# A change to a kernel

A Trainium2 kernel in Tile. Each change is traced through the code before it is run; then its result is given, and at the end why.

## The inputs

From the reference program:

~~~python
D_MODEL = 1024
BATCH = 1
SEQ = 512
DEPTH = 2
N_A_LAYERS = DEPTH // 2
N_B_LAYERS = DEPTH - N_A_LAYERS
M_EXPAND = 2
M_D_INNER = M_EXPAND * D_MODEL
M_HEADDIM = 64
M_HEADS = M_D_INNER // M_HEADDIM
M_GROUPS = 4
M_D_STATE = 128
M_D_CONV = 4
M_CHUNK = 128
M_CONV_DIM = M_D_INNER + 2 * M_GROUPS * M_D_STATE
M_IN_DIM = 2 * M_D_INNER + 2 * M_GROUPS * M_D_STATE + M_HEADS
SB_HEAD_DIM = 64
SB_HEADS = D_MODEL // SB_HEAD_DIM
SB_WIDTH = SB_HEADS * SB_HEAD_DIM
SB_BLOCK = 128
EPS = 1e-6
DEPTH_2 = 1
CHUNK = 64
PLE_DIM = 256
A_HEADS = 4
A_DK = 128
A_DV = 128
A_WIDTH = A_HEADS * A_DV
B_HEADS = 8
B_HD = 64
B_WIDTH = B_HEADS * B_HD
B_LEFT_CHUNKS = 8
B_BAND = (B_LEFT_CHUNKS + 1) * CHUNK
MAX_REL = 128
N_REL = 2 * MAX_REL + 1
D_FF = ((8 * D_MODEL // 3 + 255) // 256) * 256
IN_SIZES = (A_HEADS * A_DK, A_HEADS * A_DK, A_WIDTH, A_WIDTH,
            B_WIDTH, B_WIDTH, B_WIDTH,
            D_MODEL, D_MODEL)
D_IN = sum(IN_SIZES)
_drawn_inputs = setup_inputs
def setup_inputs(seed=0):
    out = dict(first_inputs(seed))
    for name, value in second_inputs(seed + 1).items():
        if name != "x":
            out[name + "_2"] = value
    return out
def setup_inputs(seed=0):
    import zlib
    import numpy as np
    out = dict(_drawn_inputs(seed))
    spreads = {}
    factors = {'ada_b': 4.221,
     'm_conv_b': 8.0,
     'm_d': 2.723,
     'm_norm_g': 3.727,
     'kv_ada_b': 8.0,
     'kv_norm_g': 7.299,
     'norm_mix_g_2': 7.525,
     'hgrn_onorm_g_2': 8.0,
     'attn_qnorm_g_2': 8.0,
     'attn_knorm_g_2': 8.0,
     'attn_rel_bias_2': 6.792,
     'norm_ffn_g_2': 7.11,
     'norm_ple_g_2': 64.0,
     'p_2': 3.873,
     'w_ple_gate_2': 5.779,
     'w_ple_proj_2': 3.864}
    for name, (base, spread) in spreads.items():
        noise = np.random.default_rng([zlib.crc32(name.encode()), seed]).standard_normal(out[name].shape)
        drawn = base * np.exp(spread * noise) if base else spread * noise
        out[name] = __import__('jax').numpy.asarray(drawn.astype(out[name].dtype))
    for name, factor in factors.items():
        out[name] = (out[name] * factor).astype(out[name].dtype)
    return out
~~~

## The kernel

This version passes the check below. Parts that the changes do not touch are left out, as marked.

~~~python
from contextlib import ExitStack
import numpy as np
import concourse.bass as bass
import concourse.tile as tile
from concourse import mybir
from concourse._compat import with_exitstack
from concourse.masks import make_identity
F32 = mybir.dt.float32
F32R = mybir.dt.float32r
BF16 = mybir.dt.bfloat16
AF = mybir.ActivationFunctionType
ALU = mybir.AluOpType
AX = mybir.AxisListType
PSUM = bass.MemoryType.PSUM
DRAM = bass.MemoryType.DRAM
P = 128
T = 512
NT = T // P
D = 1024
KD = D // P
EPS = 1e-6
NEG = -1.0e30
PAR = [
# ... lines 24 to 28 left out
PCOL = {}
# ... lines 30 to 33 left out
NPAR = _c
@with_exitstack
def tile_kernel(ctx: ExitStack, tc: tile.TileContext, a: dict, taps: dict = None):
# ... lines 37 to 39 left out
    def maker(pool):
        def mk(shape, dt=F32, tag=None, bufs=None):
            cnt[0] += 1
            kw = {} if bufs is None else {"bufs": bufs}
            return pool.tile(list(shape), dt, tag=tag, name=f"{tag}_{cnt[0]}", **kw)
        return mk
    con = maker(ctx.enter_context(tc.tile_pool(name="con", bufs=1)))
    wpl = maker(ctx.enter_context(tc.tile_pool(name="wpl", bufs=2)))
    slot = maker(ctx.enter_context(tc.tile_pool(name="slot", bufs=NSLOT)))
    sm = maker(ctx.enter_context(tc.tile_pool(name="sm", bufs=2)))
    psm = maker(ctx.enter_context(tc.tile_pool(name="psm", bufs=4, space=PSUM)))
    psx = maker(ctx.enter_context(tc.tile_pool(name="psx", bufs=4, space=PSUM)))
    dr = maker(ctx.enter_context(tc.tile_pool(name="dr", bufs=1, space=DRAM)))
    V, A_, G, TE = nc.vector, nc.scalar, nc.gpsimd, nc.tensor
    def S(dt=F32):
        return slot([P, T], dt, tag="s")
    def MM():
        return psm([P, T], F32, tag="mm")
    def PX():
        return psx([P, T], F32, tag="px")
    def tap(name, tiles):
        if name in taps:
            for j, t in enumerate(tiles):
                nc.sync.dma_start(taps[name][j * P:(j + 1) * P, :], t)
    ident = con([P, P], F32, "ident")
    make_identity(nc, ident)
    ones = con([P, P], F32, "ones")
# ... lines 67 to 71 left out
    G.affine_select(out=up, in_=up, pattern=[[1, P]], compare_op=ALU.is_ge, fill=0.0,
                    base=0, channel_multiplier=-1)
# ... lines 74 to 77 left out
    V.tensor_copy(identb, ident)
    negm = con([P, P], BF16, "negm")
    G.memset(negm, 0.0)
    G.affine_select(out=negm, in_=negm, pattern=[[-1, P]], compare_op=ALU.is_gt, fill=NEG,
                    base=0, channel_multiplier=1)
    par = con([P, NPAR], F32, "par")
    nc.sync.dma_start(par, a["par"])
    def pc(name, j=0, n=1):
        return par[:, PCOL[name] + j:PCOL[name] + j + n]
    def load_panel(ap, kn):
        raw = wpl([P, 2048], F32, tag="raw")
        nc.sync.dma_start(raw[:, :kn], ap)
        return raw
    def split_panel(ap, kn):
        raw = load_panel(ap, kn)
        hi = wpl([P, 2048], F32R, tag="hi")
        lo = wpl([P, 2048], F32R, tag="lo")
        A_.copy(hi[:, :kn], raw[:, :kn])
        V.tensor_tensor(lo[:, :kn], raw[:, :kn], hi[:, :kn].bitcast(F32), ALU.subtract)
        return hi, lo
    def mm3(out, wh, wl, xh, xl, start, stop):
        TE.matmul(out, wh, xh, start=start, stop=False)
        TE.matmul(out, wh, xl, start=False, stop=False)
        TE.matmul(out, wl, xh, start=False, stop=stop)
    def fm(name, blocks, xs, consume, kt=8, nw=256):
        w = a[name]
        KB = w.shape[1]
        for nb in blocks:
            ps = None
            for kb in range(KB):
                hi, lo = split_panel(w[nb, kb], kt * nw)
                if ps is None:
                    ps = [MM() for _ in range(nw // P)]
                for n in range(nw // P):
                    for k in range(kt):
                        kk = kb * kt + k
                        o = k * nw + n * P
                        mm3(ps[n], hi[:, o:o + P], lo[:, o:o + P], xs[kk][0], xs[kk][1],
                            kk == 0, kk == KB * kt - 1)
                    if kb == KB - 1:
                        consume(nb * (nw // P) + n, ps[n])
    def tm(name, nb, xs, consume):
        w = a[name]
        KB = w.shape[1]
        ps = None
        for kb in range(KB):
            hi, lo = split_panel(w[nb, kb], 2048)
            if ps is None:
                ps = [MM() for _ in range(NT)]
            for t in range(NT):
                for k in range(4):
                    kk = kb * 4 + k
                    sl = slice(t * P, (t + 1) * P)
                    wh, wl = hi[:, k * T:(k + 1) * T], lo[:, k * T:(k + 1) * T]
                    xh, xl = xs[kk]
                    TE.matmul(ps[t], xh[:, sl], wh, start=kk == 0, stop=False)
                    TE.matmul(ps[t], xh[:, sl], wl, start=False, stop=False)
                    TE.matmul(ps[t], xl[:, sl], wh, start=False, stop=kk == 4 * KB - 1)
                if kb == KB - 1:
                    consume(t, ps[t])
    def split(x):
        hi, lo = S(F32R), S(F32R)
        A_.copy(hi, x)
        V.tensor_tensor(lo, x, hi.bitcast(F32), ALU.subtract)
        return hi, lo
    def rsqrt_cols(ssq, n, width, pre=None):
        v = sm([P, 64], F32, tag="st_v")[:, :width]
        if pre is None:
            V.tensor_scalar(v, ssq, 1.0 / n, EPS, ALU.mult, ALU.add)
        else:
            V.tensor_tensor(v, ssq, pre, ALU.mult)
            V.tensor_scalar(v, v, 1.0 / n, EPS, ALU.mult, ALU.add)
        r = sm([P, 64], F32, tag="st_r")[:, :width]
        t = sm([P, 64], F32, tag="st_t")[:, :width]
        A_.activation(t, v, AF.Sqrt)
        V.reciprocal(r, t)
        V.tensor_tensor(t, r, r, ALU.mult)
        V.scalar_tensor_tensor(t, t, -0.5, v, ALU.mult, ALU.mult)
        V.scalar_tensor_tensor(r, t, 1.5, r, ALU.add, ALU.mult)
        return r
    def col_sums(ps_cols, acc):
        for t in range(NT):
            TE.matmul(ps_cols[:, t:t + 1], acc[:, t * P:(t + 1) * P], ones[:, 0:1],
                      start=True, stop=True)
    def rows(r):
        dg = S()
        for t in range(NT):
            V.tensor_scalar(dg[:, t * P:(t + 1) * P], ident, r[:, t:t + 1], None, ALU.mult)
        ps = PX()
        TE.matmul(ps, ones, dg, start=True, stop=True)
        return ps
    def sq_acc(tiles, scale=None):
        acc = S()
        for j, x in enumerate(tiles):
            kw = {} if scale is None else {"scale": scale[j]}
            if j == 0:
                A_.activation(acc, x, AF.Square, **kw)
            else:
                s = S()
                A_.activation(s, x, AF.Square, **kw)
                V.tensor_tensor(acc, acc, s, ALU.add)
        return acc
    def rms_rows(tiles):
        acc = sq_acc(tiles)
        pst = PX()
        col_sums(pst, acc)
        r = rsqrt_cols(pst[:, 0:NT], D, NT)
        return rows(r)
    ct = con([P, KD], F32, "ct")
    cth = con([P, KD], F32, "cth")
    A_.activation(cth, pc("c", 0, 8), AF.Tanh, scale=0.5)
    V.tensor_scalar(cth, cth, 0.5, 0.5, ALU.mult, ALU.add)
    V.tensor_tensor(ct, cth, pc("c", 0, 8), ALU.mult)
    ada = con([P, 64], F32, "ada")
    def ada_block(nb):
        acc = S()
        for kb in range(2):
            raw = load_panel(a["w_ada"][nb, kb], 2048)
            for k in range(4):
                kk = kb * 4 + k
                w = raw[:, k * T:(k + 1) * T]
                if kk == 0:
                    V.tensor_scalar(acc, w, ct[:, 0:1], None, ALU.mult)
                else:
                    V.scalar_tensor_tensor(acc, w, ct[:, kk:kk + 1], acc, ALU.mult, ALU.add)
        ps = PX()
        col_sums(ps, acc)
        j = nb * 4
        if j < 24:
            b = pc("ada_b", j, 4)
        elif j < 40:
            b = pc("kv_ada_b", j - 24, 4)
        else:
            b = pc("ada_b", 24 + j - 40, 4)
        V.tensor_tensor(ada[:, j:j + 4], ps[:, 0:4], b, ALU.add)
    xT = []
    for k in range(KD):
        t = S()
        nc.sync.dma_start(t, a["xT"][k * P:(k + 1) * P, :])
        xT.append(t)
    pd = dr([D, T], F32, tag="pd")
    ph = []
    for k in range(2):
        t = S()
        nc.sync.dma_start(t, a["pT"][k * P:(k + 1) * P, :])
        ph.append(split(t))
    def ple_out(j, ps):
        s = S()
        A_.copy(s, ps)
        nc.sync.dma_start(pd[j * P:(j + 1) * P, :], s)
    for nb in range(2, 4):
        ada_block(nb)
    for nb in range(0, 2):
        ada_block(nb)
    def fm_small(name, xs, consume):
        w = a[name]
        KT = len(xs)
        nw = 2048 // KT
        for nb in range(w.shape[0]):
            hi, lo = split_panel(w[nb, 0], 2048)
            for n in range(nw // P):
                ps = MM()
                for k in range(KT):
                    o = k * nw + n * P
                    mm3(ps, hi[:, o:o + P], lo[:, o:o + P], xs[k][0], xs[k][1],
                        k == 0, k == KT - 1)
                consume(nb * (nw // P) + n, ps)
    fm_small("w_ple_proj", ph, ple_out)
    def gain(name, j0, scale0, tag):
        t = con([P, KD], F32, tag)
        V.scalar_tensor_tensor(t, ada[:, scale0:scale0 + KD], 1.0, pc(name, j0, KD), ALU.add, ALU.mult)
        return t
    g0 = gain("norm_g", 0, 8, "g0")
    rb = rms_rows(xT)
    h = []
    for k in range(KD):
        t = S()
        V.tensor_tensor(t, xT[k], rb, ALU.mult)
        V.tensor_scalar(t, t, g0[:, k:k + 1], ada[:, k:k + 1], ALU.mult, ALU.add)
        h.append(split(t))
    cw = con([P, 96], F32, "cw")
    V.tensor_scalar(cw, pc("m_conv_w", 0, 96), 0.5, None, ALU.mult)
    cb = con([P, 24], F32, "cb")
    V.tensor_scalar(cb, pc("m_conv_b", 0, 24), 0.5, None, ALU.mult)
    NH = 32
    dtp = MM()
    hi, lo = split_panel(a["w_dt"][0, 0], 1024)
    for k in range(KD):
        mm3(dtp, hi[:, k * P:(k + 1) * P], lo[:, k * P:(k + 1) * P], h[k][0], h[k][1],
            k == 0, k == KD - 1)
    hp = con([NH, 4], F32, "hp")
    nc.sync.dma_start(hp[:, 0:2], a["hp"])
    A_.activation(hp[:, 2:3], hp[:, 1:2], AF.Exp)
    V.tensor_scalar(hp[:, 2:3], hp[:, 2:3], -1.0, None, ALU.mult)
    z = S()[:NH]
    V.tensor_scalar(z, dtp[:NH], hp[:, 0:1], None, ALU.add)
    u = S()[:NH]
    A_.activation(u, z, AF.Abs)
    A_.activation(u, u, AF.Exp, scale=-1.0)
    q1 = S()[:NH]
    V.tensor_scalar(q1, u, 2.0, None, ALU.add)
    V.reciprocal(q1, q1)
    sx = S()[:NH]
    V.tensor_tensor(sx, u, q1, ALU.mult)
    s2 = S()[:NH]
    V.tensor_tensor(s2, sx, sx, ALU.mult)
    V.tensor_scalar(q1, s2, 1.0 / 15, None, ALU.mult)
    for c in (13, 11, 9, 7, 5, 3):
        V.scalar_tensor_tensor(q1, q1, 1.0 / c, s2, ALU.add, ALU.mult)
    V.scalar_tensor_tensor(q1, q1, 1.0, sx, ALU.add, ALU.mult)
    V.tensor_scalar(z, z, 0.0, None, ALU.max)
    dt_ = S()[:NH]
    V.scalar_tensor_tensor(dt_, q1, 2.0, z, ALU.mult, ALU.add)
    av = S()[:NH]
    V.tensor_scalar(av, dt_, hp[:, 2:3], None, ALU.mult)
    acum = S()[:NH]
    V.tensor_tensor_scan(acum, rst[:NH], av, 0.0, ALU.mult, ALU.add)
    acd = dr([NH, T], F32, tag="acd")
    nc.sync.dma_start(acd, acum)
    acT = con([P, NT, NH], F32, "acT")
    dtT = con([P, NT, NH], F32, "dtT")
    for src, dst in ((acum, acT), (dt_, dtT)):
        ps = PX()
        for c in range(NT):
            TE.transpose(ps[:, c * NH:(c + 1) * NH], src[:, c * P:(c + 1) * P], ident[:NH, :NH])
        V.tensor_copy(dst, ps[:, 0:NT * NH].rearrange("p (c h) -> p c h", c=NT))
    ym = []
    def mamba_group(g):
        XB = {}
        xsT = [S() for _ in range(NT)]
        BT = S()
        def conv(j, ps):
            jj = j % 6
            ch = g * 4 + jj if jj < 4 else (16 + g if jj == 4 else 20 + g)
            u = S()
            A_.activation(u, ps, AF.Identity, bias=cb[:, ch:ch + 1], scale=cw[:, 72 + ch:73 + ch])
# ... lines 314 to 318 left out
            V.scalar_tensor_tensor(u, th, 1.0, u, ALU.add, ALU.mult)
            XB[jj] = u
            if jj < 5:
                pt = PX()
                for c in range(NT):
                    TE.transpose(pt[:, c * P:(c + 1) * P], u[:, c * P:(c + 1) * P], ident)
                if jj < 4:
                    for c in range(NT):
                        A_.copy(xsT[c][:, jj * P:(jj + 1) * P], pt[:, c * P:(c + 1) * P])
                else:
                    A_.copy(BT, pt)
        fm("w_xbc", range(g * 3, g * 3 + 3), h, conv)
        Bf, Cf = XB[4], XB[5]
        yt = [S() for _ in range(4)]
        state = None
        for c in range(NT):
            cs = slice(c * P, (c + 1) * P)
            gp = PX()
            TE.matmul(gp[:, 0:P], Bf[:, cs], Cf[:, cs], start=True, stop=True)
            Gm = sm([P, P], F32, tag="Gm")
            V.tensor_tensor(Gm, gp[:, 0:P], up, ALU.mult)
            if c < 3:
                xw = S()
            Es, CEs, bcs = [], [], []
            for q in range(2):
                h0 = g * 8 + q * 4
                bc = S().rearrange("p (h t) -> p h t", h=4)
                nc.sync.dma_start(bc, acd[h0:h0 + 4, cs].unsqueeze(0).to_broadcast([P, 4, P]))
                E = S().rearrange("p (h t) -> p h t", h=4)
                for hh in range(4):
                    col = acT[:, c, h0 + hh:h0 + hh + 1]
                    V.tensor_scalar(E[:, hh], bc[:, hh], col, 0.0, ALU.subtract, ALU.min)
                A_.activation(E, E, AF.Exp)
                for hh in range(4):
                    col = dtT[:, c, h0 + hh:h0 + hh + 1]
                    V.scalar_tensor_tensor(E[:, hh], E[:, hh], col, Gm, ALU.mult, ALU.mult)
                if c < 3:
                    we = sm([P, 4], F32, tag="we")
                    V.tensor_tensor(we, bc[:, :, P - 1], acT[:, c, h0:h0 + 4], ALU.subtract)
                    A_.activation(we, we, AF.Exp)
                    V.tensor_tensor(we, we, dtT[:, c, h0:h0 + 4], ALU.mult)
                    fs = slice(q * 256, (q + 1) * 256)
                    V.tensor_tensor(xw[:, fs].rearrange("p (h d) -> p h d", h=4),
                                    xsT[c][:, fs].rearrange("p (h d) -> p h d", h=4),
                                    we.unsqueeze(2).to_broadcast([P, 4, 64]), ALU.mult)
                if c > 0:
                    A_.activation(bc, bc, AF.Exp)
                    CE = S().rearrange("p (h t) -> p h t", h=4)
                    V.tensor_tensor(CE, bc, Cf[:, cs].unsqueeze(1).to_broadcast([P, 4, P]), ALU.mult)
                    CEs.append(CE)
                Es.append(E)
                bcs.append(bc)
            py = PX()
            for j in range(4):
                for e in range(2):
                    hh = 2 * j + e
                    o = py[e * 64:(e + 1) * 64, j * P:(j + 1) * P]
                    TE.matmul(o, xsT[c][:, hh * 64:(hh + 1) * 64], Es[hh // 4][:, hh % 4], start=True, stop=c == 0)
                if c > 0:
                    for e in range(2):
                        hh = 2 * j + e
                        o = py[e * 64:(e + 1) * 64, j * P:(j + 1) * P]
                        TE.matmul(o, state[:, hh * 64:(hh + 1) * 64], CEs[hh // 4][:, hh % 4], start=False, stop=True)
            for j in range(4):
                V.scalar_tensor_tensor(yt[j][:, cs], XB[j][:, cs], pc("m_d", g * 4 + j),
                                       py[:, j * P:(j + 1) * P], ALU.mult, ALU.add)
            if c < 3:
                pst = PX()
                TE.matmul(pst, BT[:, cs], xw, start=True, stop=True)
                ns = S()
                if c == 0:
                    V.tensor_copy(ns, pst)
                else:
                    for q in range(2):
                        fs = slice(q * 256, (q + 1) * 256)
                        V.tensor_tensor(ns[:, fs].rearrange("p (h d) -> p h d", h=4),
                                        state[:, fs].rearrange("p (h d) -> p h d", h=4),
                                        bcs[q][:, :, P - 1:P].to_broadcast([P, 4, 64]), ALU.mult)
                    V.tensor_tensor(ns, ns, pst, ALU.add)
                state = ns
        return yt
    def mamba_post(g, yt):
        def zc(j, ps):
            jj = j % 4
            th = S()
            A_.activation(th, ps, AF.Tanh, scale=0.5)
            V.scalar_tensor_tensor(th, th, 1.0, ps, ALU.add, ALU.mult)
            V.scalar_tensor_tensor(yt[jj], yt[jj], 0.5, th, ALU.mult, ALU.mult)
        fm("w_z", range(g * 2, g * 2 + 2), h, zc)
        acc = sq_acc(yt)
        pst = PX()
        col_sums(pst, acc)
        r = rsqrt_cols(pst[:, 0:NT], 512, NT)
        rb = rows(r)
        for j in range(4):
            V.scalar_tensor_tensor(yt[j], yt[j], pc("m_norm_g", g * 4 + j), rb, ALU.mult, ALU.mult)
            ym.append(split(yt[j]))
        tap(f"yn{g}", yt)
    for g in range(4):
        yt = mamba_group(g)
        mamba_post(g, yt)
    for nb in range(4, 16):
        ada_block(nb)
    x1 = []
    def out1(gate0):
        def f(j, ps):
            t = S()
            V.scalar_tensor_tensor(t, ps, ada[:, gate0 + j:gate0 + j + 1], f.src[j], ALU.mult, ALU.add)
            f.dst.append(t)
        return f
    f = out1(16)
    f.src, f.dst = xT, x1
    fm("w_mout", range(4), ym, f)
    tap("x1", x1)
    gk = gain("kv_norm_g", 0, 32, "gk")
    g1 = gain("norm_g", 8, 48, "g1")
    rb = rms_rows(x1)
    hk, hs = [], []
    for k in range(KD):
        xr = S()
        V.tensor_tensor(xr, x1[k], rb, ALU.mult)
        t = S()
        V.tensor_scalar(t, xr, gk[:, k:k + 1], ada[:, 24 + k:25 + k], ALU.mult, ALU.add)
        hk.append(split(t))
        V.tensor_scalar(xr, xr, g1[:, k:k + 1], ada[:, 40 + k:41 + k], ALU.mult, ALU.add)
        hs.append(split(xr))
    vt = {}
    for nb in range(2):
        def vc(t, ps, nb=nb):
            vt[t, nb] = S()
            A_.copy(vt[t, nb], ps)
        tm("w_v", nb, hk, vc)
    kf, qf, sz = {}, {}, {}
    def kc(j, ps):
        kf[j] = S()
        A_.copy(kf[j], ps)
    def qc(j, ps):
        qf[j] = S()
        A_.activation(qf[j], ps, AF.Copy, scale=0.125)
    def szc(j, ps):
        s = S()
        A_.activation(s, ps, AF.Sigmoid)
        V.tensor_tensor(s, s, ps, ALU.mult)
        sz[j] = s
    osb = []
    def sb_pair(pr):
        banks = [[(0, 3, 0)], [(1, 3, 0)], [(0, 0, 0), (0, 2, P)], [(1, 0, 0), (1, 2, P)],
                 [(0, 1, 0)], [(1, 1, 0)]]
        at = {}
        for bk in banks:
            ps = PX()
            for e, i, o in bk:
                n = (i + 1) * P
                hs_ = slice(e * 64, (e + 1) * 64)
                TE.matmul(ps[:, o:o + n], qf[pr][hs_, i * P:(i + 1) * P], kf[pr][hs_, 0:n],
                          start=True, stop=False)
                TE.matmul(ps[:, o + n - P:o + n], identb, negm, start=False, stop=True)
            w = bk[-1][2] + (bk[-1][1] + 1) * P
            sg = S()
            A_.activation(sg[:, :w], ps[:, :w], AF.Sigmoid)
            r = S()
            A_.activation(r[:, :w], ps[:, :w], AF.Sigmoid, scale=-1.0)
            for e, i, o in bk:
                n = (i + 1) * P
                seg = r[:, o:o + n]
                V.tensor_tensor_scan(seg[:, ::-1], seg[:, ::-1], zeros[:, :n], 1.0, ALU.mult, ALU.add)
            V.tensor_tensor(sg[:, :w - 1], sg[:, :w - 1], r[:, 1:w], ALU.mult)
            for e, i, o in bk:
                at[e, i] = (sg, o)
        po = PX()
        aT = {}
        for grp in ([(0, 0)], [(1, 0)], [(0, 1), (0, 3)], [(1, 1), (1, 3)], [(0, 2), (1, 2)]):
            pt = PX()
            o = 0
            s = S()
            for e, j in grp:
                aT[e, j] = (s, o)
                for i in range(j, NT):
                    src, so = at[e, i]
                    TE.transpose(pt[:, o:o + P], src[:, so + j * P:so + (j + 1) * P], ident)
                    o += P
            if grp[0][1] == 0:
                V.tensor_copy(s[:, :o], pt[:, :o])
            else:
                A_.copy(s[:, :o], pt[:, :o])
        for j in range(NT):
            n = (NT - j) * P
            for e in range(2):
                s, o = aT[e, j]
                TE.matmul(po[e * 64:(e + 1) * 64, j * P:], vt[j, pr // 4][:, pr % 4 * P + e * 64:pr % 4 * P + (e + 1) * 64],
                          s[:, o:o + n], start=j == 0, stop=j == NT - 1)
        if "osb" in taps:
            t = S()
            V.tensor_copy(t, po)
            nc.sync.dma_start(taps["osb"][pr * P:(pr + 1) * P, :], t)
        V.tensor_tensor(sz[pr], sz[pr], po, ALU.mult)
        osb.append(split(sz[pr]))
    for nb in range(4):
        fm("w_k", [nb], hk, kc)
        fm("w_sbin", [nb], hs, qc)
        fm("w_sbin", [4 + nb], hs, lambda j, ps: szc(j - 8, ps))
        for pr in (2 * nb, 2 * nb + 1):
            sb_pair(pr)
    x2 = []
    f = out1(56)
    f.src, f.dst = x1, x2
    fm("w_sbout", range(4), osb, f)
    tap("x2", x2)
    acc1 = sq_acc(x2)
    acc2 = sq_acc(x2, [pc("final_g", k) for k in range(KD)])
    pst = PX()
    col_sums(pst, acc1)
    col_sums(pst[:, NT:], acc2)
# ... lines 532 to 567 left out
    def fc(j, ps):
        u = S()
        A_.activation(u, ps, AF.Abs)
        A_.activation(u, u, AF.Exp, scale=-1.0)
        A_.activation(u, u, AF.Ln, bias=1.0)
        b = S()
        V.scalar_tensor_tensor(b, ps, 0.0, u, ALU.min, ALU.subtract)
        V.tensor_scalar(b, b, lbb[:, j:j + 1], None, ALU.add)
        A_.activation(u, b, AF.Abs, bias=lbn[:, j:j + 1])
        A_.activation(u, u, AF.Exp, scale=-1.0)
        A_.activation(u, u, AF.Ln, bias=1.0)
        V.scalar_tensor_tensor(b, b, lba[:, j:j + 1], u, ALU.max, ALU.add)
        lf[j] = b
    fm("w_fa", range(2), hm, fc)
    def qac(j, ps):
        qa[j] = S()
        A_.activation(qa[j], ps, AF.Copy, scale=float(128.0 ** -0.5))
    fm("w_qa", range(2), hm, qac)
    it = [S() for _ in range(NT)]
    tm("w_ia", 0, hm, lambda t, ps: A_.copy(it[t], ps))
    oraw = {}
    lm = []
    for l in range(7):
        hl = 1 << l
        m = con([P, 64], mybir.dt.int32, f"lm{l}")
        t1 = sm([P, 64], F32, tag="lmt")
        G.memset(t1, 1.0)
        nb = 64 // hl
        v = t1.rearrange("p (b i) -> p b i", b=nb)
        G.affine_select(out=v, in_=v, pattern=[[-2 * hl, nb], [0, hl]], compare_op=ALU.is_ge,
                        fill=0.0, base=0, channel_multiplier=1)
        G.affine_select(out=v, in_=v, pattern=[[2 * hl, nb], [0, hl]], compare_op=ALU.is_gt,
                        fill=0.0, base=hl, channel_multiplier=-1)
# ... lines 601 to 604 left out
    def hgrn(j):
# ... lines 606 to 611 left out
        M = S()
# ... lines 613 to 620 left out
        for l in range(7):
            hl = 1 << l
            nb = T // (2 * hl)
            def vw(x):
                return x.rearrange("p (b w) -> p b w", w=2 * hl)
            W = S()
# ... lines 627 to 661 left out
        st = None
        for c in range(NT):
# ... lines 664 to 668 left out
            if c < NT - 1:
                TE.matmul(psS[:, cs], EkT[:, cs], iv, start=True, stop=True)
                ns = sm([P, P], F32, tag="hst")
                if c == 0:
                    V.tensor_copy(ns, psS[:, cs])
                else:
                    V.scalar_tensor_tensor(ns, st, eb[:, c:c + 1], psS[:, cs], ALU.mult, ALU.add)
                st = ns
        o = S()
        A_.copy(o, po)
        oraw[j] = o
    for j in range(4):
        hgrn(j)
    tap("oraw", [oraw[j] for j in range(4)])
    rbx = S()[:8]
    nc.sync.dma_start(rbx[:, 0:257], a["rel"])
    rbc = con([8, 1], F32, "rbc")
    V.tensor_copy(rbc, rbx[:, 256:257])
    V.tensor_scalar(rbx[:, 0:257], rbx[:, 0:257], rbc, None, ALU.subtract)
    V.memset(rbx[:, 257:], 0.0)
    rbd = dr([8, T], F32, tag="rbd")
    nc.sync.dma_start(rbd, rbx)
    hv = rbd.rearrange("h w -> (h w)")
    Bt = []
    for q in range(4):
        HH = S().rearrange("p (h w) -> p h w", h=2)
        nc.sync.dma_start(HH, bass.AP(hv.tensor, hv.offset + 1 + q * 2 * T, [[1, P], [T, 2], [1, 256]]))
        B_ = S().rearrange("p (h w) -> p h w", h=2)
        G.tensor_copy(B_, HH[:, :, ::-1])
        G.memset(B_[0:64, :, 192:256], NEG)
        Bt.append(B_)
    qk = {}
    def qkc(which):
        def f(t, ps):
            sq = S()
            A_.activation(sq, ps, AF.Square)
            ss = sm([P, 8], F32, tag="ss")
            V.tensor_reduce(ss, sq.rearrange("p (h d) -> p h d", h=8), AX.X, ALU.add)
            r = rsqrt_cols(ss, 64, 8)
            V.tensor_tensor(sq.rearrange("p (h d) -> p h d", h=8),
                            ps.rearrange("p (h d) -> p h d", h=8),
                            r.unsqueeze(2).to_broadcast([P, 8, 64]), ALU.mult)
            qk[which, t] = sq
        return f
    tm("w_qb", 0, hm, qkc("q"))
    tm("w_kb", 0, hm, qkc("k"))
    vbt = [S() for _ in range(NT)]
    tm("w_vb", 0, hm, lambda t, ps: A_.copy(vbt[t], ps))
    qn8 = con([P, 1], F32, "qn8")
    V.tensor_scalar(qn8, pc("qn"), 0.125, None, ALU.mult)
    qkf = {}
    for which in "qk":
        for j in range(4):
            pt = PX()
            for t in range(NT):
                TE.transpose(pt[:, t * P:(t + 1) * P], qk[which, t][:, j * P:(j + 1) * P], ident)
            s = S()
            A_.activation(s, pt, AF.Copy, scale=qn8 if which == "q" else pc("kn"))
            qkf[which, j] = s
    ob = []
    def band_pair(pr):
        pT = {}
# ... lines 731 to 776 left out
    def gac(j, ps):
        th = S()
        A_.activation(th, ps, AF.Tanh, scale=0.5)
        V.scalar_tensor_tensor(th, th, 1.0, ps, ALU.add, ALU.mult)
        ga[j] = th
# ... lines 782 to 789 left out
        rb = rows(r)
# ... lines 791 to 795 left out
    def gtc(j, ps):
        th = S()
        A_.activation(th, ps, AF.Tanh, scale=0.5)
        V.tensor_scalar(th, th, 0.5, 0.5, ALU.mult, ALU.add)
        gates[j] = th
    fm("w_gates", range(8), hm, gtc)
    def bac(j, ps):
        V.tensor_tensor(gates[j], gates[j], ps, ALU.mult)
    fm_small("w_branch_a", oa, bac)
    mg = []
    def bbc(j, ps):
        V.tensor_tensor(gates[8 + j], gates[8 + j], ps, ALU.mult)
        V.tensor_tensor(gates[j], gates[j], gates[8 + j], ALU.add)
        mg.append(split(gates[j]))
    fm_small("w_branch_b", ob, bbc)
    x3 = []
    def x3c(j, ps):
        t = S()
        V.tensor_tensor(t, ps, xf[j], ALU.add)
        x3.append(t)
    fm("w_out", range(4), mg, x3c)
    tap("x3", x3)
    def normed(x, gname):
        rb = rms_rows(x)
        out = []
        for k in range(KD):
            t = S()
            V.scalar_tensor_tensor(t, x[k], pc(gname, k), rb, ALU.mult, ALU.mult)
            out.append(split(t))
        return out
    h2 = normed(x3, "norm_ffn_g_2")
    sg_, ff = {}, {}
    def gc(j, ps):
        th = S()
        A_.activation(th, ps, AF.Tanh, scale=0.5)
        V.scalar_tensor_tensor(th, th, 1.0, ps, ALU.add, ALU.mult)
        sg_[j] = th
    def uc(j, ps):
        V.scalar_tensor_tensor(sg_[j], sg_[j], 0.5, ps, ALU.mult, ALU.mult)
        ff[j] = split(sg_[j])
    for nb in range(11):
# ... lines 837 to 839 left out
    def x4c(j, ps):
        t = S()
        V.tensor_tensor(t, ps, x3[j], ALU.add)
        x4.append(t)
    fm("w_fdown", range(8), [ff[j] for j in range(22)], x4c, kt=11, nw=128)
    tap("x4", x4)
    h3 = normed(x4, "norm_ple_g_2")
    def plec(j, ps):
        th = S()
        A_.activation(th, ps, AF.Tanh, scale=0.5)
        V.tensor_scalar(th, th, 0.5, 0.5, ALU.mult, ALU.add)
        pl = S()
        nc.sync.dma_start(pl, pd[j * P:(j + 1) * P, :])
        V.tensor_tensor(th, th, pl, ALU.mult)
        V.tensor_tensor(th, th, x4[j], ALU.add)
        nc.sync.dma_start(a["out"][j * P:(j + 1) * P, :], th)
    fm("w_pgate", range(4), h3, plec)
NSLOT = 68
def layout(I):
    def pan(w, kt, nw):
        K, N = w.shape
        w = w.reshape(K // (kt * P), kt, P, N // nw, nw)
        return np.ascontiguousarray(w.transpose(3, 0, 2, 1, 4)).reshape(N // nw, K // (kt * P), P, kt * nw)
    o = {}
    cols = {
        "c": I["c"], "norm_g": I["norm_g"], "ada_b": I["ada_b"], "kv_ada_b": I["kv_ada_b"],
        "kv_norm_g": I["kv_norm_g"], "m_conv_b": I["m_conv_b"], "m_conv_w": I["m_conv_w"],
        "m_norm_g": I["m_norm_g"], "final_g": I["final_g"], "norm_mix_g_2": I["norm_mix_g_2"],
        "hgrn_lb_logits_2": I["hgrn_lb_logits_2"], "hgrn_onorm_g_2": I["hgrn_onorm_g_2"],
        "norm_ffn_g_2": I["norm_ffn_g_2"], "norm_ple_g_2": I["norm_ple_g_2"],
        "m_d": np.repeat(I["m_d"].reshape(-1), 64),
        "qn": np.tile(I["attn_qnorm_g_2"].reshape(-1), 2),
        "kn": np.tile(I["attn_knorm_g_2"].reshape(-1), 2),
    }
    o["par"] = np.ascontiguousarray(np.concatenate([cols[n].reshape(-1, P) for n, _ in PAR]).T)
    o["hp"] = np.ascontiguousarray(np.stack([I["m_dt_bias"][0], I["m_a_log"][0]], 1))
    o["rel"] = I["attn_rel_bias_2"][0]
    o["xT"] = np.ascontiguousarray(I["x"][0].T)
    o["pT"] = np.ascontiguousarray(I["p_2"][0, 0].T)
    o["w_ada"] = pan(np.concatenate([I["ada_w"][0], I["kv_ada_w"], I["ada_w"][1]], 1), 4, 512)
    mi = I["m_in_w"][0]
    o["w_z"] = pan(mi[:, :2048], 8, 256)
    order = []
    for g in range(4):
        order += list(range(2048 + g * 512, 2048 + (g + 1) * 512))
        order += list(range(4096 + g * P, 4096 + (g + 1) * P))
        order += list(range(4608 + g * P, 4608 + (g + 1) * P))
    o["w_xbc"] = pan(mi[:, order], 8, 256)
    o["w_dt"] = pan(np.concatenate([mi[:, 5120:5152], mi[:, 5024:5120]], 1), 8, 128)
    o["w_mout"] = pan(I["m_out_w"][0], 8, 256)
    o["w_k"] = pan(I["kv_w"][:, :1024], 8, 256)
    o["w_v"] = pan(I["kv_w"][:, 1024:], 4, 512)
    o["w_sbin"] = pan(I["sb_in_w"][0], 8, 256)
    o["w_sbout"] = pan(I["sb_out_w"][0], 8, 256)
    wi = I["w_in_2"][0]
    o["w_qa"] = pan(wi[:, 0:512], 8, 256)
    o["w_fa"] = pan(wi[:, 512:1024], 8, 256)
    o["w_ia"] = pan(wi[:, 1024:1536], 4, 512)
    o["w_ga"] = pan(wi[:, 1536:2048], 8, 256)
    o["w_qb"] = pan(wi[:, 2048:2560], 4, 512)
    o["w_kb"] = pan(wi[:, 2560:3072], 4, 512)
    o["w_vb"] = pan(wi[:, 3072:3584], 4, 512)
    o["w_gates"] = pan(wi[:, 3584:5632], 8, 256)
    o["w_branch_a"] = pan(I["w_branch_a_2"][0], 4, 512)
    o["w_branch_b"] = pan(I["w_branch_b_2"][0], 4, 512)
    o["w_out"] = pan(I["w_out_2"][0], 8, 256)
    o["w_fgate"] = pan(I["w_ffn_gate_2"][0], 8, 256)
    o["w_fup"] = pan(I["w_ffn_up_2"][0], 8, 256)
    o["w_fdown"] = pan(I["w_ffn_down_2"][0], 11, 128)
    o["w_pgate"] = pan(I["w_ple_gate_2"][0], 8, 256)
    o["w_ple_proj"] = pan(I["w_ple_proj_2"][0], 2, 1024)
    return o
def kernel(**inputs):
    import concourse.bacc as bacc
    from concourse.bass_utils import run_bass_kernel_spmd
    arrays = layout({k: np.asarray(v) for k, v in inputs.items()})
    nc = bacc.Bacc("TRN2", target_bir_lowering=False, num_devices=1)
    aps = {k: nc.dram_tensor(k, v.shape, mybir.dt.from_np(v.dtype), kind="ExternalInput").ap()
           for k, v in arrays.items()}
    aps["out"] = nc.dram_tensor("out", (D, T), F32, kind="ExternalOutput").ap()
    with tile.TileContext(nc) as tc:
        tile_kernel(tc, aps)
    r = run_bass_kernel_spmd(nc, [arrays], core_ids=[0])
    return np.ascontiguousarray(r.results[0]["out"].T)[None]
~~~

## The check

Each version is built for the chip and then run in the instruction-level simulator with its race detector on. The run must end, and the outputs must be finite and agree with the reference within bounds. A version can fail by a data race, a semaphore race, a deadlock, NaN or inf, wrong values, a read of memory that it has not written, or a refusal by the build. The simulator fills memory that was never written with NaN and refuses most reads of bytes that still belong to an earlier tile. Tile gives a tile its slot at its first write; tiles of one tag take their slots in the order in which the code first writes them, while other ready work may be reordered; a deadlock over slots is found when the kernel is built.

## Change 1, to the kernel above

~~~diff
--- before.py
+++ after.py
@@ -45,6 +45,7 @@
         return mk
     con = maker(ctx.enter_context(tc.tile_pool(name="con", bufs=1)))
     wpl = maker(ctx.enter_context(tc.tile_pool(name="wpl", bufs=2)))
+    ypl = maker(ctx.enter_context(tc.tile_pool(name="ypl", bufs=2)))
     slot = maker(ctx.enter_context(tc.tile_pool(name="slot", bufs=NSLOT)))
     sm = maker(ctx.enter_context(tc.tile_pool(name="sm", bufs=2)))
     psm = maker(ctx.enter_context(tc.tile_pool(name="psm", bufs=4, space=PSUM)))
@@ -89,33 +90,54 @@
         nc.sync.dma_start(raw[:, :kn], ap)
         return raw
     def split_panel(ap, kn):
-        raw = load_panel(ap, kn)
-        hi = wpl([P, 2048], F32R, tag="hi")
-        lo = wpl([P, 2048], F32R, tag="lo")
-        A_.copy(hi[:, :kn], raw[:, :kn])
-        V.tensor_tensor(lo[:, :kn], raw[:, :kn], hi[:, :kn].bitcast(F32), ALU.subtract)
+        with tc.high_priority(offset=PRI):
+            raw = load_panel(ap, kn)
+            hi = wpl([P, 2048], F32R, tag="hi")
+            lo = wpl([P, 2048], F32R, tag="lo")
+            A_.copy(hi[:, :kn], raw[:, :kn])
+            V.tensor_tensor(lo[:, :kn], raw[:, :kn], hi[:, :kn].bitcast(F32), ALU.subtract)
         return hi, lo
     def mm3(out, wh, wl, xh, xl, start, stop):
         TE.matmul(out, wh, xh, start=start, stop=False)
         TE.matmul(out, wh, xl, start=False, stop=False)
         TE.matmul(out, wl, xh, start=False, stop=stop)
-    def fm(name, blocks, xs, consume, kt=8, nw=256):
+    def fm(name, blocks, xs, consume, kt=8, nw=256, group=1):
         w = a[name]
         KB = w.shape[1]
-        for nb in blocks:
+        blocks = list(blocks)
+        sets = [blocks[:group]] + [[b] for b in blocks[group:]]
+        per = nw // P
+        for st in sets:
             ps = None
             for kb in range(KB):
-                hi, lo = split_panel(w[nb, kb], kt * nw)
+                pan = [split_panel(w[nb, kb], kt * nw) for nb in st]
                 if ps is None:
-                    ps = [MM() for _ in range(nw // P)]
-                for n in range(nw // P):
-                    for k in range(kt):
-                        kk = kb * kt + k
-                        o = k * nw + n * P
-                        mm3(ps[n], hi[:, o:o + P], lo[:, o:o + P], xs[kk][0], xs[kk][1],
-                            kk == 0, kk == KB * kt - 1)
-                    if kb == KB - 1:
-                        consume(nb * (nw // P) + n, ps[n])
+                    ps = [[MM() for _ in range(per)] for _ in st]
+                if len(st) > 1:
+                    order = [(k, i, n) for k in range(kt) for i in range(len(st)) for n in range(per)]
+                else:
+                    order = [(k, 0, n) for n in range(per) for k in range(kt)]
+                for k, i, n in order:
+                    kk = kb * kt + k
+                    o = k * nw + n * P
+                    hi, lo = pan[i]
+                    last = kk == KB * kt - 1
+                    mm3(ps[i][n], hi[:, o:o + P], lo[:, o:o + P], xs[kk][0], xs[kk][1], kk == 0, last)
+                    if last:
+                        consume(st[i] * per + n, ps[i][n])
+    def fm_small(name, xs, consume, kb=0):
+        w = a[name]
+        KT = len(xs)
+        nw = 2048 // KT
+        for nb in range(w.shape[0]):
+            hi, lo = split_panel(w[nb, kb], 2048)
+            for n in range(nw // P):
+                ps = MM()
+                for k in range(KT):
+                    o = k * nw + n * P
+                    mm3(ps, hi[:, o:o + P], lo[:, o:o + P], xs[k][0], xs[k][1],
+                        k == 0, k == KT - 1)
+                consume(nb * (nw // P) + n, ps)
     def tm(name, nb, xs, consume):
         w = a[name]
         KB = w.shape[1]
@@ -183,6 +205,15 @@
         col_sums(pst, acc)
         r = rsqrt_cols(pst[:, 0:NT], D, NT)
         return rows(r)
+    rbx = S()[:8]
+    G.dma_start(rbx[:, 0:257], a["rel"])
+    rbc = con([8, 1], F32, "rbc")
+    V.tensor_copy(rbc, rbx[:, 256:257])
+    V.tensor_scalar(rbx[:, 0:257], rbx[:, 0:257], rbc, None, ALU.subtract)
+    V.memset(rbx[:, 257:], 0.0)
+    rbd = dr([8, T], F32, tag="rbd")
+    G.dma_start(rbd, rbx)
+    hv = rbd.rearrange("h w -> (h w)")
     ct = con([P, KD], F32, "ct")
     cth = con([P, KD], F32, "cth")
     A_.activation(cth, pc("c", 0, 8), AF.Tanh, scale=0.5)
@@ -215,40 +246,25 @@
         t = S()
         nc.sync.dma_start(t, a["xT"][k * P:(k + 1) * P, :])
         xT.append(t)
-    pd = dr([D, T], F32, tag="pd")
-    ph = []
-    for k in range(2):
-        t = S()
-        nc.sync.dma_start(t, a["pT"][k * P:(k + 1) * P, :])
-        ph.append(split(t))
-    def ple_out(j, ps):
-        s = S()
-        A_.copy(s, ps)
-        nc.sync.dma_start(pd[j * P:(j + 1) * P, :], s)
-    for nb in range(2, 4):
-        ada_block(nb)
-    for nb in range(0, 2):
-        ada_block(nb)
-    def fm_small(name, xs, consume):
-        w = a[name]
-        KT = len(xs)
-        nw = 2048 // KT
-        for nb in range(w.shape[0]):
-            hi, lo = split_panel(w[nb, 0], 2048)
-            for n in range(nw // P):
-                ps = MM()
-                for k in range(KT):
-                    o = k * nw + n * P
-                    mm3(ps, hi[:, o:o + P], lo[:, o:o + P], xs[k][0], xs[k][1],
-                        k == 0, k == KT - 1)
-                consume(nb * (nw // P) + n, ps)
-    fm_small("w_ple_proj", ph, ple_out)
+    def ada_pe(nb):
+        ps = PX()
+        raws = [load_panel(a["w_ada"][nb, kb], 2048) for kb in range(2)]
+        for j in range(4):
+            for kk in range(KD):
+                o = (kk % 4) * T + j * P
+                TE.matmul(ps[:, j:j + 1], raws[kk // 4][:, o:o + P], ct[:, kk:kk + 1],
+                          start=kk == 0, stop=kk == KD - 1)
+        V.tensor_tensor(ada[:, nb * 4:nb * 4 + 4], ps[:, 0:4], pc("ada_b", nb * 4, 4), ALU.add)
+    rb = rms_rows(xT)
+    ada_block(2)
+    ada_pe(0)
+    ada_block(3)
+    ada_pe(1)
     def gain(name, j0, scale0, tag):
         t = con([P, KD], F32, tag)
         V.scalar_tensor_tensor(t, ada[:, scale0:scale0 + KD], 1.0, pc(name, j0, KD), ALU.add, ALU.mult)
         return t
     g0 = gain("norm_g", 0, 8, "g0")
-    rb = rms_rows(xT)
     h = []
     for k in range(KD):
         t = S()
@@ -266,7 +282,7 @@
         mm3(dtp, hi[:, k * P:(k + 1) * P], lo[:, k * P:(k + 1) * P], h[k][0], h[k][1],
             k == 0, k == KD - 1)
     hp = con([NH, 4], F32, "hp")
-    nc.sync.dma_start(hp[:, 0:2], a["hp"])
+    G.dma_start(hp[:, 0:2], a["hp"])
     A_.activation(hp[:, 2:3], hp[:, 1:2], AF.Exp)
     V.tensor_scalar(hp[:, 2:3], hp[:, 2:3], -1.0, None, ALU.mult)
     z = S()[:NH]
@@ -285,24 +301,28 @@
     for c in (13, 11, 9, 7, 5, 3):
         V.scalar_tensor_tensor(q1, q1, 1.0 / c, s2, ALU.add, ALU.mult)
     V.scalar_tensor_tensor(q1, q1, 1.0, sx, ALU.add, ALU.mult)
-    V.tensor_scalar(z, z, 0.0, None, ALU.max)
+    V.tensor_scalar(s2, z, 0.0, None, ALU.max)
     dt_ = S()[:NH]
-    V.scalar_tensor_tensor(dt_, q1, 2.0, z, ALU.mult, ALU.add)
+    V.scalar_tensor_tensor(dt_, q1, 2.0, s2, ALU.mult, ALU.add)
+    ld = S()[:NH]
+    V.tensor_scalar(ld, dt_, 2.0 ** -60, None, ALU.max)
+    A_.activation(ld, ld, AF.Ln)
+    V.tensor_tensor(ld, ld, z, ALU.min)
     av = S()[:NH]
     V.tensor_scalar(av, dt_, hp[:, 2:3], None, ALU.mult)
     acum = S()[:NH]
     V.tensor_tensor_scan(acum, rst[:NH], av, 0.0, ALU.mult, ALU.add)
     acd = dr([NH, T], F32, tag="acd")
-    nc.sync.dma_start(acd, acum)
+    G.dma_start(acd, acum)
+    V.tensor_tensor(acum, acum, ld, ALU.subtract)
     acT = con([P, NT, NH], F32, "acT")
-    dtT = con([P, NT, NH], F32, "dtT")
-    for src, dst in ((acum, acT), (dt_, dtT)):
+    ldT = con([P, NT, NH], F32, "ldT")
+    for src, dst in ((acum, acT), (ld, ldT)):
         ps = PX()
         for c in range(NT):
             TE.transpose(ps[:, c * NH:(c + 1) * NH], src[:, c * P:(c + 1) * P], ident[:NH, :NH])
         V.tensor_copy(dst, ps[:, 0:NT * NH].rearrange("p (c h) -> p c h", c=NT))
-    ym = []
-    def mamba_group(g):
+    def mamba_proj(g):
         XB = {}
         xsT = [S() for _ in range(NT)]
         BT = S()
@@ -327,9 +347,12 @@
                         A_.copy(xsT[c][:, jj * P:(jj + 1) * P], pt[:, c * P:(c + 1) * P])
                 else:
                     A_.copy(BT, pt)
-        fm("w_xbc", range(g * 3, g * 3 + 3), h, conv)
+        fm("w_xbc", [g * 3 + 2, g * 3, g * 3 + 1], h, conv, group=2 if g == 0 else 1)
+        return XB, xsT, BT
+    def mamba_ssd(g, XB, xsT, BT):
         Bf, Cf = XB[4], XB[5]
-        yt = [S() for _ in range(4)]
+        Y = ypl([P, 4, T], F32, tag="Y")
+        yt = [Y[:, j] for j in range(4)]
         state = None
         for c in range(NT):
             cs = slice(c * P, (c + 1) * P)
@@ -343,20 +366,18 @@
             for q in range(2):
                 h0 = g * 8 + q * 4
                 bc = S().rearrange("p (h t) -> p h t", h=4)
-                nc.sync.dma_start(bc, acd[h0:h0 + 4, cs].unsqueeze(0).to_broadcast([P, 4, P]))
+                G.dma_start(bc, acd[h0:h0 + 4, cs].unsqueeze(0).to_broadcast([P, 4, P]))
                 E = S().rearrange("p (h t) -> p h t", h=4)
                 for hh in range(4):
                     col = acT[:, c, h0 + hh:h0 + hh + 1]
-                    V.tensor_scalar(E[:, hh], bc[:, hh], col, 0.0, ALU.subtract, ALU.min)
+                    V.tensor_scalar(E[:, hh], bc[:, hh], col, ldT[:, c, h0 + hh:h0 + hh + 1],
+                                    ALU.subtract, ALU.min)
                 A_.activation(E, E, AF.Exp)
-                for hh in range(4):
-                    col = dtT[:, c, h0 + hh:h0 + hh + 1]
-                    V.scalar_tensor_tensor(E[:, hh], E[:, hh], col, Gm, ALU.mult, ALU.mult)
+                V.tensor_tensor(E, E, Gm.unsqueeze(1).to_broadcast([P, 4, P]), ALU.mult)
                 if c < 3:
                     we = sm([P, 4], F32, tag="we")
                     V.tensor_tensor(we, bc[:, :, P - 1], acT[:, c, h0:h0 + 4], ALU.subtract)
                     A_.activation(we, we, AF.Exp)
-                    V.tensor_tensor(we, we, dtT[:, c, h0:h0 + 4], ALU.mult)
                     fs = slice(q * 256, (q + 1) * 256)
                     V.tensor_tensor(xw[:, fs].rearrange("p (h d) -> p h d", h=4),
                                     xsT[c][:, fs].rearrange("p (h d) -> p h d", h=4),
@@ -379,9 +400,7 @@
                         hh = 2 * j + e
                         o = py[e * 64:(e + 1) * 64, j * P:(j + 1) * P]
                         TE.matmul(o, state[:, hh * 64:(hh + 1) * 64], CEs[hh // 4][:, hh % 4], start=False, stop=True)
-            for j in range(4):
-                V.scalar_tensor_tensor(yt[j][:, cs], XB[j][:, cs], pc("m_d", g * 4 + j),
-                                       py[:, j * P:(j + 1) * P], ALU.mult, ALU.add)
+            A_.copy(Y[:, :, cs], py.rearrange("p (j t) -> p j t", j=4))
             if c < 3:
                 pst = PX()
                 TE.matmul(pst, BT[:, cs], xw, start=True, stop=True)
@@ -396,6 +415,8 @@
                                         bcs[q][:, :, P - 1:P].to_broadcast([P, 4, 64]), ALU.mult)
                     V.tensor_tensor(ns, ns, pst, ALU.add)
                 state = ns
+        for j in range(4):
+            V.scalar_tensor_tensor(yt[j], XB[j], pc("m_d", g * 4 + j), yt[j], ALU.mult, ALU.add)
         return yt
     def mamba_post(g, yt):
         def zc(j, ps):
@@ -405,6 +426,7 @@
             V.scalar_tensor_tensor(th, th, 1.0, ps, ALU.add, ALU.mult)
             V.scalar_tensor_tensor(yt[jj], yt[jj], 0.5, th, ALU.mult, ALU.mult)
         fm("w_z", range(g * 2, g * 2 + 2), h, zc)
+        ym = []
         acc = sq_acc(yt)
         pst = PX()
         col_sums(pst, acc)
@@ -414,22 +436,28 @@
             V.scalar_tensor_tensor(yt[j], yt[j], pc("m_norm_g", g * 4 + j), rb, ALU.mult, ALU.mult)
             ym.append(split(yt[j]))
         tap(f"yn{g}", yt)
+        def oc(j, ps):
+            V.scalar_tensor_tensor(xT[j], ps, ada[:, 16 + j:17 + j], xT[j], ALU.mult, ALU.add)
+        fm_small("w_mout", ym, oc, kb=g)
+    proj = mamba_proj(0)
     for g in range(4):
-        yt = mamba_group(g)
+        yt = mamba_ssd(g, *proj)
+        if g == 0:
+            ada_block(4)
+            ada_block(5)
+        if g < 3:
+            proj = mamba_proj(g + 1)
         mamba_post(g, yt)
-    for nb in range(4, 16):
-        ada_block(nb)
-    x1 = []
+        for nb in range(6 + 3 * g, min(9 + 3 * g, 16)):
+            ada_block(nb)
+    x1 = xT
+    tap("x1", x1)
     def out1(gate0):
         def f(j, ps):
             t = S()
             V.scalar_tensor_tensor(t, ps, ada[:, gate0 + j:gate0 + j + 1], f.src[j], ALU.mult, ALU.add)
             f.dst.append(t)
         return f
-    f = out1(16)
-    f.src, f.dst = xT, x1
-    fm("w_mout", range(4), ym, f)
-    tap("x1", x1)
     gk = gain("kv_norm_g", 0, 32, "gk")
     g1 = gain("norm_g", 8, 48, "g1")
     rb = rms_rows(x1)
@@ -442,6 +470,17 @@
         hk.append(split(t))
         V.tensor_scalar(xr, xr, g1[:, k:k + 1], ada[:, 40 + k:41 + k], ALU.mult, ALU.add)
         hs.append(split(xr))
+    pd = dr([D, T], F32, tag="pd")
+    ph = []
+    for k in range(2):
+        t = S()
+        nc.sync.dma_start(t, a["pT"][k * P:(k + 1) * P, :])
+        ph.append(split(t))
+    def ple_out(j, ps):
+        s = S()
+        A_.copy(s, ps)
+        G.dma_start(pd[j * P:(j + 1) * P, :], s)
+    fm_small("w_ple_proj", ph, ple_out)
     vt = {}
     for nb in range(2):
         def vc(t, ps, nb=nb):
@@ -585,6 +624,14 @@
     fm("w_qa", range(2), hm, qac)
     it = [S() for _ in range(NT)]
     tm("w_ia", 0, hm, lambda t, ps: A_.copy(it[t], ps))
+    Bt = []
+    for q in range(4):
+        HH = S().rearrange("p (h w) -> p h w", h=2)
+        G.dma_start(HH, bass.AP(hv.tensor, hv.offset + 1 + q * 2 * T, [[1, P], [T, 2], [1, 256]]))
+        B_ = S().rearrange("p (h w) -> p h w", h=2)
+        G.tensor_copy(B_, HH[:, :, ::-1])
+        G.memset(B_[0:64, :, 192:256], NEG)
+        Bt.append(B_)
     oraw = {}
     lm = []
     for l in range(7):
@@ -680,23 +727,6 @@
     for j in range(4):
         hgrn(j)
     tap("oraw", [oraw[j] for j in range(4)])
-    rbx = S()[:8]
-    nc.sync.dma_start(rbx[:, 0:257], a["rel"])
-    rbc = con([8, 1], F32, "rbc")
-    V.tensor_copy(rbc, rbx[:, 256:257])
-    V.tensor_scalar(rbx[:, 0:257], rbx[:, 0:257], rbc, None, ALU.subtract)
-    V.memset(rbx[:, 257:], 0.0)
-    rbd = dr([8, T], F32, tag="rbd")
-    nc.sync.dma_start(rbd, rbx)
-    hv = rbd.rearrange("h w -> (h w)")
-    Bt = []
-    for q in range(4):
-        HH = S().rearrange("p (h w) -> p h w", h=2)
-        nc.sync.dma_start(HH, bass.AP(hv.tensor, hv.offset + 1 + q * 2 * T, [[1, P], [T, 2], [1, 256]]))
-        B_ = S().rearrange("p (h w) -> p h w", h=2)
-        G.tensor_copy(B_, HH[:, :, ::-1])
-        G.memset(B_[0:64, :, 192:256], NEG)
-        Bt.append(B_)
     qk = {}
     def qkc(which):
         def f(t, ps):
@@ -849,12 +879,13 @@
         A_.activation(th, ps, AF.Tanh, scale=0.5)
         V.tensor_scalar(th, th, 0.5, 0.5, ALU.mult, ALU.add)
         pl = S()
-        nc.sync.dma_start(pl, pd[j * P:(j + 1) * P, :])
+        G.dma_start(pl, pd[j * P:(j + 1) * P, :])
         V.tensor_tensor(th, th, pl, ALU.mult)
         V.tensor_tensor(th, th, x4[j], ALU.add)
         nc.sync.dma_start(a["out"][j * P:(j + 1) * P, :], th)
     fm("w_pgate", range(4), h3, plec)
-NSLOT = 68
+NSLOT = 70
+PRI = 300
 def layout(I):
     def pan(w, kt, nw):
         K, N = w.shape
@@ -886,7 +917,7 @@
         order += list(range(4608 + g * P, 4608 + (g + 1) * P))
     o["w_xbc"] = pan(mi[:, order], 8, 256)
     o["w_dt"] = pan(np.concatenate([mi[:, 5120:5152], mi[:, 5024:5120]], 1), 8, 128)
-    o["w_mout"] = pan(I["m_out_w"][0], 8, 256)
+    o["w_mout"] = pan(I["m_out_w"][0], 4, 512)
     o["w_k"] = pan(I["kv_w"][:, :1024], 8, 256)
     o["w_v"] = pan(I["kv_w"][:, 1024:], 4, 512)
     o["w_sbin"] = pan(I["sb_in_w"][0], 8, 256)
~~~

### Trace

1. Inventory, in diff order.
- New pool `ypl`, bufs=2, SBUF.
- `split_panel` runs inside `tc.high_priority(offset=PRI)`; same tags raw, hi, lo.
- `fm` gains `group`; up to `group` blocks share one pass, with MM tiles per block.
- `fm_small` moves up and takes `kb`.
- `rbx`, `rbc`, `rbd`, `hv` move to the start, with gpsimd DMAs; `Bt` moves before `hgrn`.
- `pd`, `ph`, `ple_out` move after `hs`.
- `ada_pe` does column products on TensorE; `rms_rows(xT)` moves earlier.
- `ld` and `ldT` replace `dtT`; `acum` is changed in place after its DMA.
- `mamba_group` becomes `mamba_proj` and `mamba_ssd`; y goes to `Y` [P,4,512] of tag "Y".
- `w_mout` is applied per group into `xT`, and its layout becomes 4, 512.
- `NSLOT` 68 to 70, `PRI` = 300.

2. Does the SBUF total still fit? Large pools per partition, before: slot 68 x 2048 = 139264; wpl has three tags of [P, 2048] 4-byte, bufs=2, so 3 x 2 x 8192 = 49152. Sum 188416 bytes. After: slot 70 x 2048 = 143360; wpl 49152; ypl [P, 4, 512] F32 = 8192, times 2 = 16384. Sum 208896 bytes, exactly 204 KiB.
The Trainium skill's SBUF page gives 224 KiB active less 16 KiB of DMA-descriptor scratch, about 208 KiB usable, 212992 bytes. So about 3,900 bytes remain for con and sm.

3. The printed con tiles, in bytes: ident 512, ones 512, `up` masks a [P, P] F32 product (512), negm 256 and identb 256 (bf16): 2048. acT and `ldT`, 4 x 32 x 4 = 512 each: 1024. ada 256. cw 384, cb 96. Seven `lm` tiles of 64 int32: 1792. par holds at least c 8, norm_g 16, ada_b 48, kv_ada_b 16, kv_norm_g 8, conv_b 24, conv_w 96, m_norm_g 16, final_g 8, four 1024-wide gains less one already counted, and m_d 16; 256 columns alone are 1024 bytes. Sum 2048 + 1024 + 256 + 480 + 1792 + 1024 = 6624. Allocation of `zeros` and `rst` is left out; they are read 512 columns wide, and would add up to 4096.

4. The sm pool, bufs=2: st_v, st_r, st_t at 256 each give 1536; Gm 1024; hst 1024; lmt 512; we and ss 128 more. Sum 4096 without we and ss. Without zeros and rst the total is 208896 + 6624 + 4096 = 219616, against about 208 KiB about 6,800 bytes too many. With zeros and rst it is 223712, over by about 10,900. The old version with the same small tiles is 203232, which fits by about 9,600. The growth of 20480 (16384 + 4096) consumes that room twice over. Could pool lifetimes overlap? All pools are entered through `ctx.enter_context` and stay open to the end, and each tag keeps its own slots, so no region is shared. The total exceeds 208 KiB, though it stays under the raw 224 KiB.

5. Grouped `fm`: g=0 blocks are [2, 0, 1], group 2, so sets [2, 0] and [1]. Two panels take both raw, hi and lo slots; four MM tiles take all four psm banks. Order is k, i, n; at k=7 `last` holds and consume is called for j = 4, 5, 0, 1. Then [1] gives 2, 3. `jj = j % 6` keys `XB`, so all six appear. Middle group g=2: blocks [8, 6, 7], j = 16, 17, 12..15, residues 4, 5, 0..3. This agrees with the unchanged `ch` formula. The inner lines of `conv` are partly left out.

6. `ada_pe`: do four column groups in one bank spoil one another? j=0 runs kk=0..7 fully before j=1 starts; the start clears bits, not data, per the Trainium skill's PSUM page, and column 0 is finished by then. raws[kk // 4] with `o = (kk % 4) * T + j * P` picks output column nb*512 + j*128. The weight is [128,128], the moving operand [128,1], both F32 in SBUF. nb 0 and 1 use ada_b 0 to 7, as `ada_block` did. Legal and equal.

7. `ld`: the new exponent is min(bc - (acum - ld), ld) = min(bc - acum, 0) + ld, whose Exp is dt times the old factor. `ld` = min(ln(max(dt, 2^-60)), z), and ln(softplus(z)) never exceeds z, so z only serves deep negatives. `z` is no longer clamped because the max goes to `s2`, whose last reader was the polynomial. `we` takes dt from acT, so the removed multiply is matched. `acd` is read by DMA from acum before the in-place subtract; Tile tracks that as a write after read.

8. `w_mout`: pan(…, 4, 512) gives shape [2, 4, P, 2048]. In `fm_small`, KT = 4, nw = 512, kb = g selects K rows g*512. nb=1, n=3 gives j=7. Gate columns 16..23 come from `ada_block(4)` and `(5)`, traced before `mamba_post(0)`. Updating xT in place is sound because h was formed earlier. Remaining ada blocks: 6-8, 9-11, 12-14, 15; all are written before `gk` and `g1` read them.

9. `Y`: four c passes write `Y[:, :, cs]` from PSUM by ScalarE, covering all 512 columns before the m_d update. Two Y slots serve g and g+1, and `mamba_post(g)` ends before g+2 is needed. The two projections held together take 22 slots beside xT 8 and h 16, below 70. `rbd` is written by DMA over 8 x 512 (257 columns plus the memset rest) before `hv` is read. `pd` is written before `plec`. `hgrn` and `band_pair` are partly left out and not judged.

10. Weighing. The arithmetic, ordering and PSUM use all close. The open fault is the SBUF sum: 204 KiB in three pools plus at least 10 KiB of constants and small tiles, against about 208 KiB usable. It does not depend on schedule and comes when pools are laid out, before any simulation. The remaining doubt is whether the builder really withholds the 16 KiB; without that reserve the total would fit. The forecast is a build refusal for lack of SBUF space.

Verdict before the run: the build refuses it (chance of passing: 36 in 100).

### Result

The version was refused by the build.

~~~text
ValueError: Not enough space for pool "slot" with 140 kb per partition, max_allocated=0 in MemoryType.SB. There was 132.3125 kb per partition left
  Pool allocated at kernel.py:49
  line 952, in kernel: tile_kernel(tc, aps)
~~~

## Trying a fix

Steps 2 and 4 found this. The message's 140 kb is `NSLOT` 70 at 2 KiB; its 132.3125 kb is what earlier pools leave, including the 16 KiB `ypl`. `sm` still has to follow, so the repair must save beyond the missing 7.6875 kb without starving `slot` of tiles.

~~~diff
--- before.py
+++ after.py
@@ -46,5 +46,5 @@
     con = maker(ctx.enter_context(tc.tile_pool(name="con", bufs=1)))
     wpl = maker(ctx.enter_context(tc.tile_pool(name="wpl", bufs=2)))
-    ypl = maker(ctx.enter_context(tc.tile_pool(name="ypl", bufs=2)))
+    ypl = maker(ctx.enter_context(tc.tile_pool(name="ypl", bufs=1)))
     slot = maker(ctx.enter_context(tc.tile_pool(name="slot", bufs=NSLOT)))
     sm = maker(ctx.enter_context(tc.tile_pool(name="sm", bufs=2)))
@@ -483,7 +483,8 @@
     fm_small("w_ple_proj", ph, ple_out)
     vt = {}
+    Yv = ypl([P, 4, T], F32, tag="Y")
     for nb in range(2):
         def vc(t, ps, nb=nb):
-            vt[t, nb] = S()
+            vt[t, nb] = Yv[:, t] if nb == 0 else S()
             A_.copy(vt[t, nb], ps)
         tm("w_v", nb, hk, vc)
@@ -623,5 +624,6 @@
         A_.activation(qa[j], ps, AF.Copy, scale=float(128.0 ** -0.5))
     fm("w_qa", range(2), hm, qac)
-    it = [S() for _ in range(NT)]
+    Yi = ypl([P, 4, T], F32, tag="Y")
+    it = [Yi[:, t] for t in range(NT)]
     tm("w_ia", 0, hm, lambda t, ps: A_.copy(it[t], ps))
     Bt = []
@@ -743,5 +745,6 @@
     tm("w_qb", 0, hm, qkc("q"))
     tm("w_kb", 0, hm, qkc("k"))
-    vbt = [S() for _ in range(NT)]
+    Yb = ypl([P, 4, T], F32, tag="Y")
+    vbt = [Yb[:, t] for t in range(NT)]
     tm("w_vb", 0, hm, lambda t, ps: A_.copy(vbt[t], ps))
     qn8 = con([P, 1], F32, "qn8")
@@ -840,6 +843,7 @@
     fm_small("w_branch_b", ob, bbc)
     x3 = []
+    Yx = ypl([P, 4, T], F32, tag="Y")
     def x3c(j, ps):
-        t = S()
+        t = Yx[:, j] if j < 4 else S()
         V.tensor_tensor(t, ps, xf[j], ALU.add)
         x3.append(t)
@@ -885,5 +889,5 @@
         nc.sync.dma_start(a["out"][j * P:(j + 1) * P, :], th)
     fm("w_pgate", range(4), h3, plec)
-NSLOT = 70
+NSLOT = 64
 PRI = 300
 def layout(I):
~~~

One Y buffer leaves 140.3125 kb; 64 slots take 128, leaving 12.3125 for `sm`, as much as the passing version had. After the mamba part, Y holds half of `vt`, then `it`, `vbt` and half of `x3`, so the counted peak of 68 in the FFN becomes 64. The risk is a slot deadlock at that exact count, in `sb_pair` or in left-out lines, or a left-out use of a tile that a view does not serve. Passing is likely. Chance of passing: 80 in 100.

The patched version passed the check.

The pass confirms that one Y buffer and 64 slots fit and build without a deadlock, in the simulator, not on a chip. The patch cures the refusal. It gives up the second Y buffer, so the next group's first `Y` write waits for `mamba_post`, and the rise of `NSLOT`. The FFN peak of 68 passes over left-out lines, so it is partly a guess. The moves of `vt`, `it`, `vbt` and `x3` were not tested alone.

## Why change 1 failed

A pool must fit in what the pools already open leave, whatever the schedule; the message applies that rule to `slot`, and the SBUF page's usable size agrees with it. If the limit is about 208 KiB, the space taken before `slot` other than by `wpl` and `ypl` is 11.6875 KiB, likely `con`. Before the change there was no `ypl`, and by this reckoning 148.3125 KiB stood free for 68 slots.

On a chip. The build refuses this version, so no program exists and nothing reaches a chip.

The trace in hindsight. The forecast was right. Steps 2 and 4 decided it: 204 KiB in three pools that "stay open to the end". Step 3 undercounts: "The printed con tiles" sum to 6624, yet `ct`, `cth`, `g0`, `gk`, `g1` (32 bytes each), `hp` (16), `rbc` and `qn8` (4 each) are missing, 184 bytes, and the named `par` columns come to at least 280, 1120 bytes. The totals in step 4 carry this shortfall, so the excess is larger, and the old version's room smaller, than it states. The omission only strengthens the finding. Its `zeros` and `rst` term rested on left-out allocations. The message agrees with the 16 KiB reserve doubted in step 10: without it the other space taken would be 27.6875 KiB, far above the count.

To carry over. When a change adds a pool or raises a slot count, add up in bytes all pools open at the same time, constants included, against the about 208 KiB per partition that the SBUF page gives as usable.
